# A change to a kernel

A Trainium2 kernel in raw Bass. Each change is traced through the code before it is run; then its result is given, and at the end why.

## The inputs

From the reference program:

~~~python
D_MODEL = 1024
BATCH = 1
SEQ = 512
DEPTH = 4
N_MIXERS = 3
SB_HEAD_DIM = 128
SB_HEADS = D_MODEL // SB_HEAD_DIM
DIFF_HALF_DIM = 128
DIFF_HEADS = D_MODEL // (2 * DIFF_HALF_DIM)
MEM_HEAD_DIM = 64
MEM_HEADS = 4
MEM_LEN = 256
MEM_WIDTH = MEM_HEADS * MEM_HEAD_DIM
MIX_WIDTH = D_MODEL
IN_WIDTH = 3 * MIX_WIDTH + MEM_WIDTH
OUT_IN_WIDTH = MIX_WIDTH + MEM_WIDTH
CONV_WIDTH = 3
D_FF = -(-8 * D_MODEL // (3 * 256)) * 256
BLOCK_Q = 128
N_DIFF = (DEPTH + 1) // 3
N_CONV = DEPTH // 3
NORM_EPS = 1e-6
HEAD_NORM_EPS = 1e-5
LAMBDA_STD = 0.1
DEPTH_2 = 1
D_A = D_MODEL
SGU_CHUNK = 128
SGU_GROUPS = 8
RWKV_HEAD = 64
D_B = D_MODEL
N_HEADS_B = D_B // RWKV_HEAD
LORA_W = _lora_dim(1.8, 0.5)
LORA_A = _lora_dim(1.8, 0.5)
LORA_G = _lora_dim(0.6, 0.8)
C_B = 3 * D_B + LORA_W + LORA_A + LORA_G
P_TOTAL = 2 * D_A + C_B + 2 * D_MODEL
D_FF_2 = 4 * D_MODEL
LN_EPS = 1e-5
GN_EPS = 64e-5
_first_inputs = second_inputs
_narrow_inputs = second_inputs
def setup_inputs(seed=0):
    out = dict(first_inputs(seed))
    for name, value in second_inputs(seed + 1).items():
        if name != "x":
            out[name + "_2"] = value
    return out
def setup_inputs(seed=0):
    import zlib
    import numpy as np
    out = dict(_drawn_inputs(seed))
    spreads = {}
    factors = {}
    for name, (base, spread) in spreads.items():
        noise = np.random.default_rng([zlib.crc32(name.encode()), seed]).standard_normal(out[name].shape)
        drawn = base * np.exp(spread * noise) if base else spread * noise
        out[name] = __import__('jax').numpy.asarray(drawn.astype(out[name].dtype))
    for name, factor in factors.items():
        out[name] = (out[name] * factor).astype(out[name].dtype)
    return out
~~~

## The kernel

This version passes the check below. Parts that the changes do not touch are left out, as marked.

~~~python
import math
from contextlib import ExitStack
import numpy as np
import concourse.bass as bass
from concourse import mybir
F32 = mybir.dt.float32
F32R = mybir.dt.float32r
ALU = mybir.AluOpType
ACT = mybir.ActivationFunctionType
AX = mybir.AxisListType
S_ = 512
D = 1024
# ... lines 13 to 57 left out
    def up(self, *keys, by=1):
        self.n += by
        for k in keys:
            self.value[k] = self.n
        return self.handle, by
    def at(self, key):
        return self.handle, self.value[key] if self.counted else 0
    def now(self):
        return self.handle, self.n
class Nothing:
    def then_inc(self, sem, by):
        return self
class Engine:
    def __init__(self, e):
        self.e, self.passed, self.table = e, {}, None
    def wait_ge(self, sem, value):
        if self.e is not None and self.passed.get(id(sem), 0) < value:
            self.passed[id(sem)] = value
            self.e.wait_ge(sem, value)
# ... lines 77 to 93 left out
    def tt(self, out, a, b, op):
        return self.e.tensor_tensor(out, a, b, op) if self.e else Nothing()
    def ts(self, out, a, s1, s2, op0, op1=None):
        if not self.e:
            return Nothing()
        return self.e.tensor_scalar(out, a, s1, s2, op0, op1) if op1 is not None else self.e.tensor_scalar(out, a, s1, None, op0)
# ... lines 100 to 128 left out
class Job:
    def __init__(self, name, W, l, c0, ncols, parts, post, width=256, form="T", ntok=4, norm=None, bank=None, needs=(), gives=(), arg=None, lat=0.0,
                 later=(), dve=0.69):
        self.name, self.W, self.l, self.c0, self.ncols, self.post = name, W, l, c0, ncols, post
# ... lines 133 to 145 left out
def job_steps(job, grain=2):
    out = []
    for cg in range(job.c0, job.c0 + job.ncols, job.width):
# ... lines 149 to 152 left out
        for pi, (k0, kc, src, a0) in enumerate(job.parts):
            for mi in range(tiles):
                for ka in range(0, kc, grain):
# ... lines 156 to 158 left out
                    out.append(Step("mm", job, cg, pi, mi, ka, kb, pe=cols * (kb - ka), group=(job.name, cg, pi), last=last,
                                    needs=job.needs if cg == job.c0 and pi == 0 else job.later if pi else (),
                                    lat=job.lat if end else 0.0, act=tiles / 2 * 1.75 if end and job.form == "N" else 1.05 if mi == 0 and ka == 0 and grain > 1 else 0.0,
                                    dve=1.25 if mi == 0 and ka == 0 and not end else job.dve * tiles if end and job.form == "T" else 0.0,
                                    gives=job.gives if end and cg + job.width >= job.c0 + job.ncols else ()))
    return out
def abreast(jobs):
    units = []
    for j in jobs:
        steps = job_steps(j)
        units.append([[s for s in steps if s.args[2] == pi] for pi in range(len(j.parts))])
    return [s for pi in range(max(len(u) for u in units)) for u in units if pi < len(u) for s in u[pi]]
def arrange(*chains, even=0):
    t, free, given, at, ready, holder, out = 0.0, [0.0] * 3, {}, [0] * len(chains), [0.0] * len(chains), None, []
    left = [sum(s.pe + s.lat for s in c) for c in chains]
    while any(i < len(c) for i, c in zip(at, chains)):
        best = None
        for n, c in enumerate(chains):
# ... lines 177 to 183 left out
            if best is None or rank < best:
# ... lines 185 to 206 left out
        out.append(s)
    return out
def stick_steps(l, heads, u):
    out = []
    for h in heads:
# ... lines 212 to 215 left out
        for b in range(3):
            out += [Step("stick_mask", l, h, u, b, far=0.0, wait=0.0, pool=(0.6, 1.1, 0.6)[b], needs=[("sigma", l, h, b)],
# ... lines 218 to 225 left out
def diff_steps(l, heads, u):
    out = []
    for h in heads:
# ... lines 229 to 237 left out
        out += [Step("diff_values", l, h, u, pe=4.4, lat=3.3, needs=[("turned", l, h, 0)] + ([("mem", l)] if h >= 2 else []), gives=[("free", l, h)]),
# ... lines 239 to 260 left out
def qkv_jobs(l):
    W, jobs = ("w_in", l), []
    a = [(0, KT, "a", 0)]
    jobs.append(Job(("mq", l), W, l, 3 * D, 256, a, "mq", norm=2 * l, gives=[("mq", l)], bank=[2, 3]))
    for g in range(4):
# ... lines 266 to 270 left out
        jobs.append(Job(("q", l, g), W, l, 256 * g, 256, a, "q", norm=2 * l, needs=scored, arg=g))
        jobs.append(Job(("k", l, g), W, l, D + 256 * g, 256, a, "k", norm=2 * l, arg=g))
        jobs.append(Job(("v", l, g), W, l, 2 * D + 256 * g, 256, a, "v", form="N", norm=2 * l, needs=free, arg=g, gives=[("qkv", l, g)]))
    return jobs
def conv_jobs(l):
    W, jobs = ("w_in", l), []
    a = [(0, KT, "a", 0)]
    jobs.append(Job(("mq", l), W, l, 3 * D, 256, a, "mq", norm=2 * l, gives=[("mq", l)]))
    for g in range(4):
        jobs.append(Job(("cc", l, g), W, l, D + 256 * g, 256, a, "conv_c", norm=2 * l, arg=g))
        jobs.append(Job(("ch", l, g), W, l, 2 * D + 256 * g, 256, a, "conv_h", norm=2 * l, arg=g))
        jobs.append(Job(("cb", l, g), W, l, 256 * g, 256, a, "conv_b", norm=2 * l, arg=g, needs=[("mem", l)] if g >= 2 else [],
                        gives=[("head", l, 2 * g), ("head", l, 2 * g + 1)]))
    return jobs
def ffn_jobs(l, W1, W2, chunks, up0, gate, up, last, norm, after):
    jobs, c, end = [], 0, sum(chunks[-1])
    a = [(0, KT, "a", 0)]
    for f0, n in chunks:
        while c < min(f0 + n + 2, end):
            if gate:
                jobs.append(Job((gate, l, c), W1, l, 128 * c, 256, a, gate, norm=norm, arg=c))
            jobs.append(Job((up, l, c), W1, l, up0 + 128 * c, 256, a, up, norm=norm, arg=c))
# ... lines 293 to 301 left out
        if last == "last":
            jobs.append(Job(("down", l, f0), W2, l, 0, D, parts, last if done else "tokens", width=512, form="W", arg=f0))
        else:
            jobs.append(Job(("down", l, f0), W2, l, 0, D, parts, last if done else "add", norm=after))
    return jobs
CHUNKS = [(0, 4), (4, 4), (8, 4), (12, 4), (16, 6)]
SEVEN = ("ffn_gate", "ffn_up")
# ... lines 309 to 312 left out
def ffn_steps(l):
    jobs = ffn_jobs(l, ("w_ffn_in", l), ("w_ffn_out", l), CHUNKS, FF, "ffn_gate", "ffn_up", "x", 2 * l + 1, 2 * l + 2 if l + 1 < DEPTH else 9)
    ups = {j.arg: j for j in jobs if j.post == "ffn_up"}
    gates = {j.arg: j for j in jobs if j.post == "ffn_gate"}
    downs = {f0: j for (f0, n), j in zip(CHUNKS, [j for j in jobs if j.name[0] == "down"])}
    first = abreast([gates[0], ups[0]])
    for job in (gates[2], ups[2]):
        first += seven_steps(job) if job.post in FIRST_SEVEN else job_steps(job)
    main = []
    for i, step in enumerate(first):
# ... lines 323 to 325 left out
        main.append(step)
    before = 0
    for f0, n in CHUNKS[1:]:
# ... lines 329 to 331 left out
        units, at = [side[i:i + len(side) // 4] for i in range(0, len(side), len(side) // 4)], 0
        for i in range(n):
            job = (gates, ups)[i % 2][f0 + i // 2 * 2]
            main += seven_steps(job) if job.post in SEVEN else job_steps(job)
            while at < -(-4 * (i + 1) // n):
                main += units[at]
                at += 1
        before = f0
# ... lines 340 to 376 left out
FORMS = (("A11", 0, 0, "X", ("B", 0, 0)), ("S1", 1, 0, "Y", ("T", 0)), ("A22", 2, None, "Z2", ("T", 3)), ("A12", 0, 1, "Z1", ("B", 1, 0)),
         ("S2", 1, 1, "X", ("T", 1)), ("S4", 3, 1, "Y", ("B", 1, 1)), ("S3", 3, 0, "X", ("T", 2)))
# ... lines 379 to 401 left out
def the_order():
    stages = []
    def stage(ring, *chains, even=0):
        stages.append((ring, arrange(*chains, even=even)))
    order_mem = [Step("load_mem")]
# ... lines 407 to 411 left out
    load = [Step("begin", lat=17.0), Step("turn_rows", pe=0.35, lat=1.0, gives=["rows"])] + [Step("load_x", k, pe=0.45, lat=1.5) for k in range(KT + 1)]
    stage([0, 1, 2, 3], load, order_mem[:9] + [Step("mem_norm")] + order_mem[9:] + [Step("mem_lambda", needs=["rows"])])
    stage([0], [Step("mem_first")])
    for l in range(DEPTH):
# ... lines 416 to 426 left out
        stages.append((ring, both[:cut]))
        stages.append(([0, 1, 2, 3, 4, 5], both[cut:]))
        stages.append(([0, 1, 2, 3], ffn_steps(l)))
# ... lines 430 to 446 left out
    for i, job in enumerate(held_jobs()):
# ... lines 448 to 468 left out
    order, plan, unit, bank = [], Plan(), {}, {}
    for ring, steps in stages:
        turn, later, soon = 0, [], []
        for s in steps:
            if s.name not in ("norm", "first_mean", "mem_norm"):
                order += later
                later = []
            if s.name in ("mm", "smm"):
                order += [e for n, e in soon if n <= 0]
                soon = [(n - 1, e) for n, e in soon if n > 0]
            if s.name == "smm":
                job, i, ja, jb = s.args
                if i == 0 and ja == 0:
                    unit[job.name] = plan.seven(job)
                    bank[job.name] = [ring[(turn + x) % len(ring)] for x in range(2)]
                    turn += 2
                u, (P, Q) = unit[job.name], bank[job.name]
                if ja == 0:
                    order += {0: [("split_high", u + 3), ("split_low", u + 2)], 1: [("split_low", u + 3)], 4: [("split_high", u + 4)],
                              5: [("split_high", u + 5), ("split_low", u + 4)], 6: [("split_high", u + 6), ("split_low", u + 5)]}.get(i, [])
                order.append(("smm", job, i, ja, jb, u, P, Q))
                if jb == 4 and i in SNAPS:
                    order.append(("snap", job, SNAPS[i], P, Q))
                if jb == 4 and i >= 5:
                    h = i - 5
                    if h == 0:
                        later = [("s_sum", job, h, P)]
                    else:
                        soon.append((1, ("s_sum", job, h, Q)))
                    soon += [(1 + 2 * h, ("s_act", job, h)), (3 + 2 * h, ("s_low", job, h))]
                continue
            if s.name != "mm":
                order.append((s.name,) + s.args)
                continue
            job, cg, pi, mi, ka, kb = s.args
            key = (job.name, cg, pi)
            if key not in unit:
                k0, kc = job.parts[pi][:2]
                unit[key] = plan.plain(job.W, k0, kc, cg, job.width, s.side)
                order += [("split_high", unit[key] + AHEAD), ("split_low", unit[key] + AHEAD - 1)]
            tile = (job.name, cg, mi // 2 if job.form == "N" else mi)
            if tile not in bank:
                if job.bank is None:
                    bank[tile] = ring[turn % len(ring)]
                    turn += 1
                else:
                    bank[tile] = job.bank[tile[2]]
            order.append(("mm", job, cg, pi, mi, ka, kb, unit[key], bank[tile]))
            if pi == len(job.parts) - 1 and kb == job.parts[pi][1] and (job.form != "N" or mi % 2):
                later = [("evict", job, cg, tile[2], bank[tile])]
        order += later + [e for n, e in soon]
    out = []
    summed = set()
    for e in order:
        u = e[1] if e[0] in ("split_high", "split_low") and e[1] < len(plan.units) else None
        first = u is not None and plan.units[u].kind == "A11 A12"
        if e[0] == "smm" and e[2] == SUM_AT and e[3] == 0:
            x = next((x for x in range(e[5] + 4, min(e[5] + 6, len(plan.units))) if plan.units[x].kind == "A11 A12"), None)
            if x is not None:
                out.append(("combine", x, 0))
                summed.add(x)
        if first and e[0] == "split_high" and u not in summed:
            out.append(("combine", u, 0))
        out.append(e)
        if u is not None and plan.units[u].kind == "A22" and e[0] == "split_low":
            out.append(("combine", u - 2, 1))
    return out, plan
class Load:
    def __init__(self, W, k0, kc, c0, width, slot, after):
        self.W, self.k0, self.kc, self.c0, self.width, self.slot, self.after = W, k0, kc, c0, width, slot, after
class Unit:
    def __init__(self, kind, n, loads):
        self.kind, self.n, self.loads = kind, n, loads
class Plan:
    def __init__(self):
        self.units, self.loads, self.next, self.freed_by, self.last_side, self.last_sums = [], [], 0, {}, {}, {}
        self.before_sums = None
    def load(self, W, k0, kc, c0, width, slot, until):
        after = self.freed_by.get(slot)
        if slot == SIDE and W[1] not in self.last_side:
            after = ("side", W[1])
        self.freed_by[slot] = until
        self.loads.append(Load(W, k0, kc, c0, width, slot, after))
        return len(self.loads) - 1
    def plain(self, W, k0, kc, c0, width, side):
        u, slot = len(self.units), SIDE if side else self.next
        if not side:
            self.next = (self.next + 1) % NSLOT
        self.units.append(Unit("plain", kc * width, [self.load(W, k0, kc, c0, width, slot, u)]))
        self.units[u].width = width
        if side:
            self.last_side[W[1]] = u
        return u
    def seven(self, job):
        u = len(self.units)
        self.next = (self.next + self.next % 2) % NSLOT
        loads = [self.load(job.W, 4 * x, 4, job.c0, 256, self.next + x, u + 3) for x in range(2)]
        self.next = (self.next + 2) % NSLOT
        self.units += [Unit(kind, n, loads) for kind, n in (("A11 A12", USZ), ("S1 S2", USZ), ("A22", USZ // 2), ("S3 S4", USZ))]
        self.units[u].norm = job.norm
        self.units[u].sums_before = self.before_sums
        self.last_sums[job.norm] = self.before_sums = u + 1
        return u
GAIN = {**{2 * l: 8 * l for l in range(DEPTH)}, **{2 * l + 1: 32 + 8 * l for l in range(DEPTH)}, 9: 224, 10: 192, 11: None}
ROOT = 232
LN_W, LN_B = 208, 216
BY_TOKEN = (0, 2, 6)
SUMS_LATER = 3
STICK = [(0, 0), (1, 0), (2, 0), (1, 384)]
DIAG = [0, 512, 1024, 896]
FLAT = [(0, 0, 512), (1, 512, 512), (2, 1024, 256)]
class Semaphores:
    def __init__(self, new):
        self.all = []
        def t(name):
            self.all.append(Tally(new(name)))
            return self.all[-1]
        self.ident_in, self.rows_in, self.mem_in, self.const_in = t("ident_in"), t("rows_in"), t("mem_in"), t("const_in")
        self.gain_in, self.tables_in, self.more_rows_in = t("gain_in"), t("tables_in"), t("more_rows_in")
        self.x_in = [t(f"x_in{q}") for q in range(4)]
        self.weights_in = [t(f"weights_in{s}") for s in range(NSLOT + 1)]
        self.kv_out, self.kv_in = [t(f"kv_out{l}") for l in range(DEPTH)], t("kv_in")
        self.x_spill, self.x_back, self.sgu_w_in, self.sgu_in = t("x_spill"), t("x_back"), t("sgu_w_in"), t("sgu_in")
        self.out, self.last_in = t("out"), t("last_in")
        self.held_out = [t(f"held_out{i}") for i in range(2)]
        self.held_in, self.gate_in = [t(f"held_in{i}") for i in range(2)], [t(f"gate_in{i}") for i in range(4)]
        self.v_in, self.scan_in = [t(f"v_in{q}") for q in range(4)], t("scan_in")
# ... lines 596 to 599 left out
        self.act_evict, self.act_attn, self.act_value, self.act_turn = t("act_evict"), t("act_attn"), t("act_value"), t("act_turn")
        self.rw_act = [t(f"rw_act{u}") for u in range(2)]
        self.weight_lo, self.norm_lo, self.evict, self.operand_lo = t("weight_lo"), t("norm_lo"), t("evict"), t("operand_lo")
        self.dve_attn, self.dve_value = t("dve_attn"), t("dve_value")
        self.rw_dve = [t(f"rw_dve{u}") for u in range(2)]
        self.snap, self.combine, self.t_in, self.t_sum, self.t_high, self.t_low = (
            t("snap"), t("combine"), t("t_in"), t("t_sum"), t("t_high"), t("t_low"))
        self.zeros, self.square_sum, self.gated, self.diagonal = t("zeros"), t("square_sum"), t("gated"), t("diagonal")
# ... lines 608 to 610 left out
class Kernel:
    def __init__(self, d, m, P, sems, order, plan):
        self.d, self.m, self.P, self.S, self.order, self.plan = d, m, P, sems, order, plan
# ... lines 614 to 635 left out
    def weights(self, u):
        x = self.plan.units[u]
        return [self.m[y][u % NSLOT][:, 0:x.n].rearrange("p (k n) -> p k n", n=x.width) for y in ("hi", "lo")]
    def seven_weights(self, u, i):
        x = self.plan.units[u]
        a = [self.m[y][u % NSLOT][:, 0:x.n] for y in ("hi", "lo")]
        if x.kind == "A22":
            return [y.rearrange("p (j n) -> p j n", n=128) for y in a]
        return [y.rearrange("p (j a n) -> p j a n", a=2, n=128)[:, :, i, :] for y in a]
    def raw_pair(self, u):
        s = self.plan.loads[self.plan.units[u].loads[0]].slot
        return self.m["raw"][:, s * USZ:(s + 2) * USZ].rearrange("p (j n) -> p j n", n=512)
    def source(self, u):
        x = self.plan.units[u]
        if x.kind == "plain":
            s = self.plan.loads[x.loads[0]].slot
            return (self.m["raw_side"][:, 0:x.n] if s == SIDE else self.m["raw"][:, s * USZ:s * USZ + x.n])
        if x.kind == "S1 S2":
            return self.m["sums"][:, :, :, :].rearrange("p j a n -> p (j a n)")
        r = self.raw_pair(u)
        if x.kind == "A11 A12":
            return r.rearrange("p j (a n) -> p j a n", a=2)[:, :, :, 0:128]
        return r[:, :, 384:512] if x.kind == "A22" else r[:, :, 128:384]
    def split(self, u, y):
        x, a = self.plan.units[u], self.m[y][u % NSLOT]
        a = a[:, 0:x.n]
        if x.kind == "A11 A12":
            return a.rearrange("p (j a n) -> p j a n", a=2, n=128)
        if x.kind in ("A22", "S3 S4"):
            return a.rearrange("p (j n) -> p j n", j=4)
        return a
    def landed(self, e, u):
        for i in self.plan.units[u].loads:
            e.wait_ge(*self.S.weights_in[self.plan.loads[i].slot].at(i))
# ... lines 670 to 672 left out
def tensor_program(e, K):
    m, P, S, c = K.m, K.P, K.S, K.c
# ... lines 675 to 681 left out
    def load_mem():
# ... lines 683 to 701 left out
    def load_x(k):
# ... lines 703 to 711 left out
    def mm(job, cg, pi, mi, ka, kb, u, b):
# ... lines 713 to 720 left out
        if kb == kc and mi == (job.width // 128 if job.form == "T" else job.ntok) - 1:
            signals.append(("unit", u))
# ... lines 723 to 750 left out
        if last_part and kb == kc and (job.form != "N" or mi % 2):
            tile = mi // 2 if job.form == "N" else mi
            signals.append((job.name, cg, tile))
# ... lines 754 to 756 left out
    def smm(job, i, ja, jb, u, p, q):
        _, group, a, place, (kind, *x) = FORMS[i]
# ... lines 759 to 768 left out
        for j in range(ja, jb):
            if kind == "B":
# ... lines 771 to 856 left out
    def stick_scores(l, h, u):
# ... lines 858 to 860 left out
        for i, done in ((3, 0), (2, None), (0, 1), (1, 2)):
            b, o = STICK[3 - i]
            t = e.mm(P[:, B + b, o:o + 128 * i + 128], m["q"][:, qi, 128 * i:128 * i + 128], m["k"][:, qi, 0:128 * i + 128], True, True, True)
            if done is not None:
# ... lines 865 to 905 left out
    def diff_values(l, h, u):
# ... lines 907 to 955 left out
    def rw_decay(p, u):
        e.wait_ge(*S.rw_dve[u].at((p, "rk")))
        take(3 * u + 1)
        e.mm(bank(3 * u + 1), K.const(K_BONES), m["rw"][u]["S2"], True, True).then_inc(*S.rw_product[u].up((p, "bonus")))
        rw_free(u, 1, S.rw_dve[u], (p, "bonus"))
    def rw_turn(p, u, n):
        A = m["rw"][u]
        e.wait_ge(*S.rw_dve[u].at((p, ("KR0", "nb", "kd")[n])))
        if n:
            j = (2, 0)[n - 1]
            take(3 * u + j)
            turn(3 * u + j, (A["aa"], A["S2"])[n - 1], (p, "turn", n), u)
# ... lines 968 to 979 left out
    def rw_gram(p, u, n):
        A, js = m["rw"][u], ((2, 1), (0, 2))[n]
        src = (A["aa"], A["S2"])[n]
# ... lines 983 to 1019 left out
    def rw_level_a(p, u, n):
# ... lines 1021 to 1024 left out
        across(u, plain((A["cs"], A["S1"])[n % 2]), turned(A["k"]), False).then_inc(*S.rw_product[u].up((p, "U", n)))
# ... lines 1026 to 1127 left out
    def rw_chain(p, u, ck):
        A = m["rw"][u]
        hs, cs, before = [slice(64 * h, 64 * h + 64) for h in range(2)], slice(64 * ck, 64 * ck + 64), slice(64 * ck - 64, 64 * ck)
# ... lines 1131 to 1133 left out
        if ck < 7:
            for hr in hs:
                t = e.mm(P[hr, 3 * u + 2, 0:64], A["aa"][hr, cs], A["S1"][hr, before], True, True, True)
# ... lines 1137 to 1139 left out
        for hr in hs:
            t = e.mm(P[hr, 3 * u, cs], A["S1"][hr, before], A["KR"][hr, 1, cs], True, True, True)
# ... lines 1142 to 1185 left out
    todo = dict(load_mem=load_mem, turn_rows=turn_rows, load_x=load_x, norm=norm, first_mean=first_mean, mem_norm=mem_norm,
                mem_lambda=mem_lambda, mem_scores=mem_scores, mem_turn=mem_turn, mem_values=mem_values, stick_scores=stick_scores, stick_turn=stick_turn, stick_values=stick_values,
                diff_scores=diff_scores, diff_turn=diff_turn, diff_values=diff_values, diff_mean=diff_mean,
# ... lines 1189 to 1192 left out
    for name, *args in K.order:
        if name in todo:
            todo[name](*args)
def scalar_program(e, K):
    m, P, S, c, v, st = K.m, K.P, K.S, K.c, K.v, K.st
# ... lines 1198 to 1200 left out
    def split_high(u):
        if u >= len(K.plan.units):
            return
        K.landed(e, u)
        kind = K.plan.units[u].kind
        if kind == "S1 S2":
            e.wait_ge(*S.combine.at((u - 1, "S2")))
        elif kind == "S3 S4":
            e.wait_ge(*S.combine.at((u - 3, "S4")))
# ... lines 1210 to 1212 left out
    def snap(job, what, p, q):
# ... lines 1214 to 1220 left out
        if what == "u2":
            snapped.append(job.name)
        e.act(out, place, ACT.Copy).then_inc(*S.snap.up((job.name, what)))
    def s_act(job, h):
        key = (job.name, job.c0, h)
        if job.post == "ffn_gate":
            w = m["scr"][:, h, :]
            e.wait_ge(*S.evict.at(key))
            e.act(w, w, ACT.Silu).then_inc(*S.act_turn.up(key))
        else:
            f = job.arg + h
            e.wait_ge(*S.evict.at(("y",) + key))
            e.act(m["bH"][:, ring_slot(job.l, f), :], m["scr"][:, 2 + h, :], ACT.Copy).then_inc(*S.act_turn.up(key))
# ... lines 1234 to 1247 left out
    def norm_tile(n, k):
# ... lines 1249 to 1256 left out
        if gc is not None and k:
            high()
        e.wait_ge(*S.evict.at(("x", n, k)))
        if k == 0 and n - 1 in K.plan.last_sums:
            e.wait_ge(*S.weight_lo.at(K.plan.last_sums[n - 1]))
# ... lines 1262 to 1265 left out
        else:
            if k > 2:
                e.wait_ge(*S.square_sum.at((n, k - 2)))
            e.act((m["sq"][:, :], m["scr"][:, 3, :])[k % 2], x, ACT.Square, scale).then_inc(*S.square.up((n, k)))
        if gc is not None and not k:
# ... lines 1271 to 1275 left out
    def load_mem():
# ... lines 1277 to 1297 left out
    def load_x(k):
# ... lines 1299 to 1301 left out
    def rsqrt(key, out, mean, j=0):
# ... lines 1303 to 1306 left out
    def norm(n):
        rsqrt(n, m["R"][:, :], bank(7), 5 if n == 9 else 0)
# ... lines 1309 to 1324 left out
    def evict(job, cg, tile, b):
        o, key, post = bank(b), (job.name, cg, tile), job.post
        mt = (cg - (0 if job.post in ("add", "x") else job.c0)) // 128 + tile
# ... lines 1328 to 1368 left out
        elif post == "ffn_gate":
            w = m["scr"][:, tile, :]
            e.wait_ge(*S.evict.at(key))
            e.act(w, w, ACT.Silu).then_inc(*S.act_turn.up(key))
        elif post in ("ffn_up", "ffn2"):
            f = job.arg + tile
            e.wait_ge(*S.evict.at(("y",) + key))
            e.act(m["bH"][:, ring_slot(job.l, f), :], m["scr"][:, 2 + tile, :], ACT.Copy).then_inc(*S.act_turn.up(key))
        elif post == "lora":
# ... lines 1378 to 1381 left out
            tmp = m["rw"][k % 2][("S1", "S1", "S2")[k]][0:n]
# ... lines 1383 to 1393 left out
        elif post == "last":
# ... lines 1395 to 1399 left out
            e.act(m["scr"][:, q, :], x, ACT.Square, accum=st[:, 8 + 4 * j + q:9 + 4 * j + q]).then_inc(*S.act_turn.up(("square sum", j, q)))
# ... lines 1401 to 1469 left out
    def diff_values(l, h, u):
# ... lines 1471 to 1510 left out
    def rw_norm(p, u):
        A, mine = m["rw"][u], S.rw_act[u]
        e.wait_ge(*S.rw_dve[u].at((p, "kk_norm")))
        e.act(A["S1"], A["S1"], ACT.Ln, 2.0 ** 20, eps(3)).then_inc(*mine.up())
        e.wait_ge(*mine.now())
        e.act(A["S1"], A["S1"], ACT.Exp, -0.5, eps(4)).then_inc(*mine.up((p, "kk_inv")))
    def rw_decay(p, u):
# ... lines 1518 to 1521 left out
        e.act(A["S1"], A["cs"], ACT.Exp).then_inc(*mine.up((p, "e1")))
        e.wait_ge(*S.rw_dve[u].at((p, "bonus")))
        e.act(A["S2"], A["cs"], ACT.Exp, -1.0).then_inc(*mine.up((p, "e2")))
# ... lines 1525 to 1581 left out
    def load_gate(i):
        e.wait_ge(*S.gate_in[i % 4].at(i))
        e.act(m["scr"][:, i % 4, :], m["scr"][:, i % 4, :], ACT.Sigmoid).then_inc(*S.act_turn.up(("gate", i)))
# ... lines 1585 to 1604 left out
    def turn_x(k):
        e.wait_ge(*S.turned.at(("x by token", k)))
        for q in range(4):
            t = e.act(m["xt"][q][:, 128 * k:128 * k + 128], P[:, 4 + k % 2, 128 * q:128 * q + 128], ACT.Copy)
        t.then_inc(*S.act_evict.up(("x by token", k)))
    todo = dict(load_mem=load_mem, load_x=load_x, norm=norm, mem_norm=mem_norm, mem_lambda=mem_lambda, mem_scores=mem_scores, mem_turn=mem_turn,
                mem_values=mem_values, stick_sigma=stick_sigma, stick_turn=stick_turn, stick_values=stick_values,
                diff_scores=diff_scores, diff_turn=diff_turn, diff_values=diff_values, diff_mean=diff_mean, first_mean=first_mean,
                lora_tail=lora_tail, rw_lora=rw_lora, rw_unit=rw_unit, rw_norm=rw_norm, rw_decay=rw_decay, rw_turn=rw_turn,
                rw_level_a=rw_level_a, rw_init=rw_init, rw_solve=rw_solve, rw_known=rw_known, rw_chain=rw_chain, rw_out=rw_out, rw_root=rw_root,
                rw_store=rw_store, sgu_gelu=sgu_gelu, first_gates=first_gates,
                sgu_inverse=sgu_inverse, sgu_norm=sgu_norm, sgu_mix=sgu_mix, turn_x=turn_x, split_high=split_high, evict=evict,
                snap=snap, s_act=s_act, t_in=t_in, t_high=t_high)
    for name, *args in K.order:
        if name in todo:
            todo[name](*args)
def vector_program(e, K):
    m, P, S, c, v, st = K.m, K.P, K.S, K.c, K.v, K.st
    bank = K.bank
    written = {}
    lam0 = 0.8 - 0.6 * math.exp(-0.3)
    def split_low(u):
        if u >= len(K.plan.units) or u < AHEAD and u < S.weight_lo.n:
            return
        e.wait_ge(*S.weight_hi.at(u))
        e.tt(K.split(u, "lo"), K.source(u), K.split(u, "hi").bitcast(F32), ALU.subtract).then_inc(*S.weight_lo.up(u))
    def combine(u, part):
        r, s = K.raw_pair(u), m["sums"]
        A11, A21, A12, A22 = [r[:, :, 128 * i:128 * i + 128] for i in range(4)]
        S1, S2 = s[:, :, 0, :], s[:, :, 1, :]
        if part == 0:
            K.landed(e, u)
            e.wait_ge(*S.meansq.at(K.plan.units[u].norm))
            if K.plan.units[u].sums_before is not None:
                e.wait_ge(*S.weight_lo.at(K.plan.units[u].sums_before))
            e.tt(S1, A21, A22, ALU.add).then_inc(*S.combine.up((u, "S1")))
            e.wait_ge(*S.combine.now())
            e.tt(S2, S1, A11, ALU.subtract).then_inc(*S.combine.up((u, "S2")))
            e.tt(A21, A11, A21, ALU.subtract).then_inc(*S.combine.up((u, "S3")))
        else:
            e.wait_ge(*S.combine.at((u, "S2")))
            e.wait_ge(*S.weight_lo.at(u))
            e.tt(A12, A12, S2, ALU.subtract).then_inc(*S.combine.up((u, "S4")))
    def s_sum(job, h, b):
        key = (job.name, job.c0, h)
        w, y = m["scr"][:, h, :], m["scr"][:, 2 + h, :]
        o = w if job.post == "ffn_gate" else y
        o2 = o.rearrange("p (a n) -> p a n", a=2)
        e.wait_ge(*S.product.at(("seven", job.name, 5 + h)))
        e.wait_ge(*S.snap.at((job.name, "u2")))
        if h == 0:
            t = e.tt(o2, m["kept"][:, 0], P[:, b, :].rearrange("p (a n) -> p a n", a=2), ALU.add)
        else:
            t = e.tt(o2, m["kept2"][:, :, :], P[:, b, 0:256].unsqueeze(1).to_broadcast([128, 2, 256]), ALU.add)
        t.then_inc(*S.evict.up(("sum", job.name, h)))
        e.wait_ge(*S.evict.now())
        if job.post == "ffn_gate":
            e.wait_ge(*S.rstd.at(job.norm))
# ... lines 1663 to 1668 stand in the diff
        return ("ffn_gate", job.l, job.arg), 128 * job.arg, h
    def s_low(job, h):
        if job.post == "ffn_up":
            f = job.arg + h
            e.wait_ge(*S.act_turn.at((job.name, job.c0, h)))
            e.tt(m["bL"][:, ring_slot(job.l, f), :], m["scr"][:, 2 + h, :], m["bH"][:, ring_slot(job.l, f), :].bitcast(F32), ALU.subtract
                 ).then_inc(*S.operand_lo.up(("b", job.l, f)))
    def t_sum(n, j):
        a, t, x, k = m["ta"][j % 2], m["tt"][j % 2], m["x"], 2 * j + 1
        B11, B12, x21, x22, g = a[:, 0:256], a[:, 256:512], x[:, k, 0:256], x[:, k, 256:512], v[:, GAIN[n] + k:GAIN[n] + k + 1]
        e.wait_ge(*S.evict.at(("x", n, k)))
        e.wait_ge(*S.t_in.at((n, j)))
        if j >= 2:
            e.wait_ge(*S.t_low.at((n, j - 2)))
        e.tt(t[:, 0, :], B12, B11, ALU.subtract).then_inc(*S.evict.up())
        e.stt(t[:, 2, :], x22, g, B12, ALU.mult, ALU.subtract)
        e.wait_ge(*S.evict.now())
        e.stt(t[:, 1, :], x22, g, t[:, 0, :], ALU.mult, ALU.subtract).then_inc(*S.evict.up())
        e.wait_ge(*S.evict.now())
        e.stt(t[:, 3, :], x21, g, t[:, 1, :], ALU.mult, ALU.subtract).then_inc(*S.t_sum.up((n, j)))
    def t_low(n, j):
        e.wait_ge(*S.t_high.at((n, j)))
        e.tt(m["tL"][j][:, :, :], m["tt"][j % 2][:, :, :], m["tH"][j][:, :, :].bitcast(F32), ALU.subtract).then_inc(*S.t_low.up((n, j)))
    def norm_low(n, k):
        gc = GAIN[n]
        if gc is not None:
            e.wait_ge(*S.norm_hi.at((n, k)))
            e.stt(m["aL"][:, k, :], m["x"][:, k, :], v[:, gc + k:gc + k + 1], m["aH"][:, k, :].bitcast(F32), ALU.mult, ALU.subtract
                  ).then_inc(*S.norm_lo.up((n, k)))
    def load_mem():
        e.wait_ge(*S.turned.at("gain"))
        e.cp(v[:, 88:96], P[:, 3, 0:8]).then_inc(*S.evict.up("gain"))
        split_low(0)
        for k in range(KT):
            e.wait_ge(*S.norm_hi.at(("mem", k)))
            e.wait_ge(*S.square.at(("mem", k)))
            e.stt(m["memL"][:, k, :], P[:, k, 0:256], v[:, 88 + k:89 + k], m["memH"][:, k, :].bitcast(F32), ALU.mult, ALU.subtract
                  ).then_inc(*S.norm_lo.up(("mem", k)))
            if k == 4:
                split_low(1)
        split_low(2)
    def turn_rows():
        e.wait_ge(*S.turned.at("rows"))
        e.cp(v[:, 0:88], P[:, 6, 0:88])
        e.cp(v[:, 96:384], P[:, 6, 96:384]).then_inc(*S.evict.up("rows"))
        e.wait_ge(*S.evict.now())
        e.tt(st[:, 0:1], v[:, 104:105], v[:, 105:106], ALU.mult)
        e.tt(st[:, 1:2], v[:, 106:107], v[:, 107:108], ALU.mult)
        e.tt(v[:, GAIN[9]:GAIN[9] + 8], v[:, 96:104], v[:, 128:136], ALU.mult).then_inc(*S.evict.up("final gain"))
        e.tt(v[:, ROOT:ROOT + 8], v[:, 96:104], v[:, 96:104], ALU.mult).then_inc(*S.evict.up("lambda"))
    def load_x(k):
        if k < KT:
            e.wait_ge(*S.turned.at(("x", k)))
            e.cp(m["x"][:, k, :], bank(4 + k % 2)).then_inc(*S.evict.up(("x", 0, k)))
            written[k] = ("x", 0, k)
        if k:
            norm_low(0, k - 1)
    def mem_lambda():
        e.wait_ge(*S.const_in.at(0))
        e.wait_ge(*S.rstd.at("lambda"))
# ... lines 1729 to 1732 left out
    def evict(job, cg, tile, b):
        o, key, post, R = bank(b), (job.name, cg, tile), job.post, m["R"][:, :]
        mt = (cg - (0 if job.post in ("add", "x") else job.c0)) // 128 + tile
# ... lines 1736 to 1743 left out
        elif post in ("add", "x"):
# ... lines 1745 to 1765 left out
        elif post in ("tokens", "last"):
# ... lines 1767 to 1781 left out
        elif post == "mq":
# ... lines 1783 to 1787 left out
            e.tt(m["mq"][:, mt, :], o, R, ALU.mult).then_inc(*S.evict.up(key))
        elif post in ("q", "k"):
            e.wait_ge(*S.rstd.at(job.norm))
            e.stt(m[post][:, 2 * (job.arg % 2) + tile, :], o, 128 ** -0.5 if post == "q" else 1.0, R, ALU.mult, ALU.mult
                  ).then_inc(*S.evict.up(key))
        elif post == "conv_c":
            e.wait_ge(*S.rstd.at(job.norm))
            e.tt(m["cc"][:, tile, :], o, R, ALU.mult).then_inc(*S.evict.up(key))
        elif post == "conv_h":
            ch, u, y, g = 2 * job.arg + tile, m["cu"][:, tile, :], m["cy"][:, tile, :], job.arg
            e.wait_ge(*S.gated.at((("cc", job.l, g), D + 256 * g, tile)))
# ... lines 1799 to 1807 left out
        elif post == "conv_b":
            ch, y, g = 2 * job.arg + tile, m["cy"][:, tile, :], job.arg
            e.wait_ge(*S.gated.at((("ch", job.l, g), 2 * D + 256 * g, tile)))
# ... lines 1811 to 1813 left out
        elif post == "ffn_gate":
            e.wait_ge(*S.rstd.at(job.norm))
            e.tt(m["scr"][:, tile, :], o, R, ALU.mult).then_inc(*S.evict.up(key))
        elif post in ("ffn_up", "ffn2"):
            w, y, f = m["scr"][:, tile, :], m["scr"][:, 2 + tile, :], job.arg + tile
            if post == "ffn_up":
                e.wait_ge(*S.gated.at((("ffn_gate", job.l, job.arg), 128 * job.arg, tile)))
                e.tt(y, o, w, ALU.mult).then_inc(*S.evict.up(key, ("y",) + key))
            else:
                e.wait_ge(*S.rstd.at(job.norm))
                e.tt(w, o, R, ALU.mult).then_inc(*S.evict.up(key))
# ... lines 1825 to 1829 left out
        elif post == "lora":
            k = job.arg + tile
            n = 32 if k == 2 else 128
            out, tmp = m["rw"][0]["S0"][0:n] if k == 2 else m["lx"][0:n, k, :], m["rw"][k % 2][("S1", "S1", "S2")[k]][0:n]
            e.wait_ge(*S.rstd.at(9))
            e.tt(tmp, o[0:n], R[0:n], ALU.mult).then_inc(*S.evict.up(key))
# ... lines 1836 to 1838 left out
        elif post == "shift":
            name, j, p, u = job.arg
            A = m["rw"][u]
            tmp = A["S1" if j == 1 else "S2"]
            e.wait_ge(*S.rstd.at(9))
            e.tt(tmp, o, R, ALU.mult).then_inc(*S.evict.up(key))
# ... lines 1845 to 1849 left out
        elif post == "held":
            i = job.arg + (cg - job.c0) // 128 + tile
            e.wait_ge(*S.rstd.at(9))
            e.wait_ge(*S.held_out[i % 2].at(i - 2))
            e.tt(m["hold"][i % 2], o, R, ALU.mult).then_inc(*S.evict.up(key))
        elif post == "mix_b":
            i = 2 * job.arg + tile
            e.wait_ge(*S.act_turn.at(("gate", i)))
            e.tt(m["mixed"][:, i, :], o, m["scr"][:, i % 4, :], ALU.mult).then_inc(*S.evict.up(key))
        elif post == "mix_a":
            k = 2 * job.arg + tile
            y, w = m["mixed"][:, k, :], m["scr"][:, k % 4, :]
            e.wait_ge(*S.act_turn.at(("gate", 8 + k)))
# ... lines 1863 to 1970 left out
    def rw_norm(p, u):
        A, mine = m["rw"][u], S.rw_dve[u]
        e.wait_ge(*S.rw_product[u].at((p, "kk2")))
        e.ts(A["S1"], bank(3 * u), 1e-24, None, ALU.max).then_inc(*mine.up((p, "kk_norm")))
    def rw_key(p, u):
        A, mine = m["rw"][u], S.rw_dve[u]
        e.wait_ge(*S.rw_act[u].at((p, "kk_inv")))
        e.tt(A["kk"], A["kk"], A["S1"], ALU.mult).then_inc(*mine.up((p, "unit")))
        e.wait_ge(*S.rw_act[u].at((p, "aa")))
        e.wait_ge(*mine.now())
        e.ts(A["S1"], A["aa"], 1.0, K.vec(4, p), ALU.subtract, ALU.mult).then_inc(*mine.up())
        e.wait_ge(*mine.now())
        e.stt(A["k"], A["S1"], 1.0, A["k"], ALU.add, ALU.mult).then_inc(*mine.up((p, "k")))
    def rw_bonus(p, u):
# ... lines 1985 to 1987 left out
        e.stt(A["S2"], A["r"], K.vec(5, p), A["k"], ALU.mult, ALU.mult).then_inc(*mine.up((p, "rk")))
# ... lines 1989 to 2003 left out
    def rw_scale(p, u, n):
        A, mine = m["rw"][u], S.rw_dve[u]
        chunks = A["S1"].rearrange("p (n t) -> p n t", t=64)
        if n:
            e.tt(A["S2"], A["k"], A["S2"], ALU.mult).then_inc(*mine.up((p, "kd")))
            return
        e.wait_ge(*S.rw_act[u].at((p, "e1")))
        e.tt(A["KR"][:, 1, :], A["r"], A["S1"], ALU.mult)
# ... lines 2012 to 2015 left out
        e.tt(A["aa"], A["aa"], A["S2"], ALU.mult).then_inc(*mine.up((p, "nb")))
# ... lines 2017 to 2035 left out
    def rw_first(p, u):
# ... lines 2037 to 2043 left out
        level_mask(u, A["S1"], 1).then_inc(*mine.up((p, "X", 1)))
# ... lines 2045 to 2047 left out
    def rw_level_a(p, u, n):
        A = m["rw"][u]
        if n < 5:
# ... lines 2051 to 2054 left out
            level_mask(u, (A["cs"], A["S1"])[(n + 1) % 2], n + 1).then_inc(*S.rw_dve[u].up((p, "X", n + 1)))
# ... lines 2056 to 2077 left out
    def rw_known(p, u):
        A, mine = m["rw"][u], S.rw_dve[u]
        e.wait_ge(*S.rw_product[u].at((p, "BQ")))
        for x in range(2):
            decay = A["dc"].rearrange("p (q x) -> p x q", x=2)[:, x, 0:4 - x].unsqueeze(2).to_broadcast([128, 4 - x, 64])
            e.tt(by_parity(A["S1"])[:, x, 0:4 - x, :], q8(P[:, 3 * u + x, 0:256])[:, 0:4 - x, :], decay, ALU.mult
                 ).then_inc(*mine.up((p, "B", x), *[(p, "S", 1)] * x))
    def rw_chain(p, u, ck):
        A, S_ = m["rw"][u], m["rw"][u]["S1"][:, 64 * ck:64 * ck + 64]
# ... lines 2087 to 2114 left out
        up = c[:, K_UP:K_UP + 128].unsqueeze(1).to_broadcast([128, 4, 128])
# ... lines 2116 to 2152 left out
        if g:
            sgu_low(g - 1)
        if g == KT - 1:
            sgu_low(g)
    def sgu_low(g):
        e.wait_ge(*S.act_turn.at(("sgu", g)))
        e.tt(m["aL"][:, g, :], (m["acc"], m["sq"])[g % 2][:, :], m["aH"][:, g, :].bitcast(F32), ALU.subtract
             ).then_inc(*S.operand_lo.up(("sgu", "s", g)))
    todo = dict(load_mem=load_mem, turn_rows=turn_rows, load_x=load_x, mem_lambda=mem_lambda, mem_scores=mem_scores, mem_probs=mem_probs,
                mem_values=mem_values, stick_weights=stick_weights, stick_values=stick_values, diff_scores=diff_scores,
                diff_probs=diff_probs, diff_mean=diff_mean, first_end=first_end, lora_tail=lora_tail, rw_lora=rw_lora, rw_unit=rw_unit,
                rw_norm=rw_norm, rw_key=rw_key, rw_bonus=rw_bonus, rw_centre=rw_centre, rw_decay=rw_decay, rw_scale=rw_scale, rw_gram=rw_gram, rw_first=rw_first, rw_level_a=rw_level_a, rw_level_z=rw_level_z,
                rw_level_b=rw_level_b, rw_level_c=rw_level_c, rw_solve=rw_solve, rw_transfer=rw_transfer,
                rw_known=rw_known, rw_chain=rw_chain, rw_out=rw_out, rw_end=rw_end, rw_store=rw_store, sgu_turn=sgu_turn, sgu_stats=sgu_stats,
                sgu_shift=sgu_shift, sgu_sums=sgu_sums, sgu_mix=sgu_mix, split_low=split_low, evict=evict,
                combine=combine, s_sum=s_sum, s_low=s_low, t_sum=t_sum, t_low=t_low)
    for name, *args in K.order:
        if name in todo:
            todo[name](*args)
def pool_program(e, K):
    m, S = K.m, K.S
    R = m["R"][:, :]
    def square_sum(n, k, acc, sq):
        e.wait_ge(*S.square.at((n, k)))
        if k > 1:
            e.wait_ge(*S.square_sum.at((n, k - 1)))
        e.tt(acc, acc, sq, ALU.add).then_inc(*S.square_sum.up((n, k)))
    def load_mem():
        e.memset(m["rows"][:, :, :], 0.0).then_inc(*S.zeros.up("rows"))
        for k in range(1, KT):
            square_sum("mem", k, m["memT"][:, 0, :], m["memT"][:, k, :])
    def load_x(k):
        if 0 < k < KT:
            square_sum(0, k, m["acc"][:, :], (m["sq"][:, :], m["scr"][:, 3, :])[k % 2])
    def evict(job, cg, tile, b):
        key, post = (job.name, cg, tile), job.post
        mt = (cg - (0 if job.post in ("add", "x") else job.c0)) // 128 + tile
        if post == "x" and job.norm == SUMS_LATER:
            if mt == KT - 1:
                e.wait_ge(*S.norm_lo.at((job.norm, mt)))
                for k in range(1, 5):
                    square_sum(job.norm, k, m["acc"][:, :], m["squares"][k])
                e.wait_ge(*S.evict.at("last squares"))
                e.wait_ge(*S.square_sum.at((job.norm, 4)))
                e.tt(m["acc"][:, :], m["acc"][:, :], m["squares"][5], ALU.add).then_inc(*S.square_sum.up((job.norm, KT - 1)))
        elif post == "x" and mt:
            square_sum(job.norm, mt, m["acc"][:, :], (m["sq"][:, :], m["scr"][:, 3, :])[mt % 2])
            if job.norm == 9:
                square_sum("plain", mt, m["plain"][:, :], m["psq"][:, mt % 2, :])
        elif post == "ffn_gate":
            w = m["scr"][:, tile, :]
            e.wait_ge(*S.act_turn.at(key))
            e.tt(w, w, R, ALU.mult).then_inc(*S.gated.up(key))
        elif post == "conv_c":
            w = m["cc"][:, tile, :]
            e.wait_ge(*S.evict.at(key))
            e.tt(w, w, R, ALU.mult).then_inc(*S.gated.up(key))
        elif post == "conv_h":
# ... lines 2211 to 2221 stand in the diff
        e.tt(sq[:, 0, :], sq[:, 0, :], sq[:, 1, :], ALU.add).then_inc(*S.square_sum.up(("head", l, h)))
    def stick_mask(l, h, u, n):
        b, cols = FLAT[n][0], ((384,), (768, 896), (1152,))[n]
        for name, A, fill in (("rest", m["sP"][u], 1.0), ("sigma", m["sA"][u], 0.0)):
            e.wait_ge(*S.act_attn.at((name, l, h, b)))
# ... lines 2227 to 2233 stand in the diff
def sync_program(e, K):
    m, d, S = K.m, K.d, K.S
    freed = {}
    for i, load in enumerate(K.plan.loads):
        freed.setdefault(load.after, []).append(i)
    def fetch(i):
        x = K.plan.loads[i]
        s, n, w = x.slot, x.kc * x.width, x.width
        if s == SIDE and x.after == ("side", x.W[1]):
            e.wait_ge(*S.attended.at(("mem_values", x.W[1], 3)))
        elif x.after is not None:
            e.wait_ge(*S.weight_lo.at(x.after))
        raw = m["raw_side"][:, 0:n] if s == SIDE else m["raw"][:, s * USZ:s * USZ + n]
        e.dma(raw.rearrange("p (k n) -> p k n", n=w),
              d[x.W[0]][x.W[1], x.k0 * 128:(x.k0 + x.kc) * 128, x.c0:x.c0 + w].rearrange("(k p) n -> p k n", p=128)
              ).then_inc(*S.weights_in[s].up(i, by=16))
    def split_low(u):
        if u > 2:
            for i in freed.get(u, []):
                fetch(i)
    def fetch_side(l):
        for i in freed.get(("side", l), []):
            fetch(i)
    def norm(n):
        if n % 2 == 0 and 0 < n < 2 * DEPTH:
            e.wait_ge(*S.weight_lo.at(K.plan.last_side[n // 2 - 1]))
            reload(n // 2)
    def load_mem():
        xs = d["x"][0].rearrange("(t p) d -> p t d", p=128)
        e.dma(m["c"][:, 0:128], d["const"][:, 0:128]).then_inc(*S.ident_in.up(0, by=16))
        e.dma(m["memn"][:, :, :], d["mem"][0].rearrange("(t p) d -> p t d", p=128)).then_inc(*S.mem_in.up(0, by=16))
        fetch(0)
        fetch(1)
        e.dma(m["c"][:, 128:K_LH], d["const"][:, 128:K_LH]).then_inc(*S.const_in.up(by=16))
        e.dma(m["c"][:, K_EPS:K_END], d["const"][:, K_EPS:K_END]).then_inc(*S.const_in.up(0, by=16))
        fetch(2)
        fetch(3)
        e.wait_ge(*S.zeros.at("rows"))
        for j in range(2):
            put_row(e, K, S.more_rows_in, 2, 32 * j, d["shift_b_2"][0, j, 0:26 * 128])
            put_row(e, K, S.more_rows_in, 2, 32 * j + 26, d["shift_b_2"][0, j, 26 * 128:3360], 32)
        for i, src in ((0, d["g_mix_2"][0]), (8, d["g_ffn_2"][0]), (9, d["g_final_2"]), (10, d["sgu_ln_w_2"][0]),
                       (11, d["sgu_ln_b_2"][0])):
            put_row(e, K, S.more_rows_in, 1, 8 * i, src)
        for q in range(4):
            e.dma(m["xn"][:, q, :], xs[:, q, :]).then_inc(*S.x_in[q].up(0, by=16))
            if q % 2:
                fetch(4 + q // 2)
        e.dma(m["c"][:, K_LH:K_EPS], d["const"][:, K_LH:K_EPS]).then_inc(*S.tables_in.up(0, by=16))
        fetch(6)
    def mem_store(l):
        e.wait_ge(*S.evict.at((("memk", l), 0, 1)))
        e.wait_ge(*S.act_evict.at((("memv", l), 256, 0)))
        e.dma(d["kv"][l], m["kvs"][:, l % 2, :]).then_inc(*S.kv_out[l].up(0, by=16))
    def reload(l):
        e.dma(m["kv"][:, :, :].rearrange("p a n -> p (a n)"), d["kv"][l]).then_inc(*S.kv_in.up(l, by=16))
    def mem_first():
        for l in range(DEPTH):
# ... lines 2292 to 2310 left out
    def evict(job, cg, tile, b):
# ... lines 2312 to 2316 left out
        elif job.post == "held":
            i = job.arg + (cg - job.c0) // 128 + tile
# ... lines 2319 to 2340 left out
    def load_gate(i):
# ... lines 2342 to 2352 left out
        e.dma(m["scr"][:, i % 4, :], d["held"][8 + i]).then_inc(*S.gate_in[i % 4].up(i, by=16))
# ... lines 2354 to 2378 left out
    todo = dict(load_mem=load_mem, mem_store=mem_store, mem_first=mem_first, norm=norm, fetch_side=fetch_side, first_store=first_store,
                rw_begin=rw_begin, evict=evict, load_v=load_v, first_u=first_u, load_gates=load_gates, sgu_load=sgu_load,
                sgu_mix=sgu_mix, load_x_back=load_x_back, last_gain=last_gain, finish=finish, split_low=split_low)
    for name, *args in K.order:
        if name in todo:
            todo[name](*args)
def memory_map(nc):
    pos = [(int(nc.sbuf_base) + 63) // 64 * 64]
    m = {}
    def at(name, shape, dt=F32, off=None):
        n = 4 * int(np.prod(shape))
        o = pos[0] if off is None else off
        if off is None:
            pos[0] += (n + 63) // 64 * 64
        m[name] = nc.alloc_sbuf_tensor_at(name, [128] + list(shape), dt, offset=o)
        return o
# ... lines 2395 to 2409 left out
    at("R", [S_])
# ... lines 2411 to 2413 left out
    at("scr", [4, S_])
# ... lines 2415 to 2445 left out
    m["squares"] = [None, m["sq"][:, :], m["scr"][:, 3, :]] + [m["squares"][:, j, :] for j in range(5)]
# ... lines 2447 to 2466 left out
        at(n, sh, dt, off=r[0])
# ... lines 2468 to 2475 left out
    for u in range(2):
        rows, (nat, LG, WU) = m[f"rw_rows{u}"], ((2, 6, 0), (0, 4, 8))[u]
        rw = dict(nat=rows[:, nat:nat + 4, :], LG=rows[:, LG:LG + 4, :].rearrange("p (n h) (q f) -> p n h q f", h=2, f=128), WU=rows[:, WU:WU + 2, :])
        for n, sh in (("S0", [S_]), ("S1", [S_]), ("S2", [S_]), ("r", [S_]), ("k", [S_]), ("v", [S_]), ("aa", [S_]), ("kk", [S_]),
# ... lines 2480 to 2482 left out
        m["rw"].append(rw)
    m["lwX"] = []
    for u in range(2):
        at(f"lwX{u}", [128], F32R, off=ex + 10240 + 512 * u)
        m["lwX"].append(m[f"lwX{u}"])
# ... lines 2488 to 2502 left out
def second_order_program(nc, d):
    m = memory_map(nc)
    order, plan = the_order()
    with ExitStack() as ctx:
        psum = ctx.enter_context(nc.psum_tensor("P", [128, 8, 512], F32))
        S = Semaphores(lambda name: ctx.enter_context(nc.semaphore(name)))
        K = Kernel(d, m, psum, S, order, plan)
# ... lines 2510 to 2532 left out
def kernel(**inputs):
# ... lines 2534 to 2537 left out
    for name in _INS:
        a = np.ascontiguousarray(inputs[name])
        arrays[f"in_{name}_dram"] = a
        d[name] = nc.dram_tensor(f"in_{name}_dram", a.shape, mybir.dt.from_np(a.dtype), kind="ExternalInput").ap()
    c = constants()
    arrays["const_dram"] = c
    d["const"] = nc.dram_tensor("const_dram", c.shape, F32, kind="ExternalInput").ap()
    d["spill"] = nc.dram_tensor("spill_dram", (128, KT * S_), F32, kind="Internal").ap()
    d["held_v"] = nc.dram_tensor("held_v_dram", (128, 4, D), F32, kind="Internal").ap()
    d["held"] = nc.dram_tensor("held_dram", (24, 128, S_), F32, kind="Internal").ap()
    d["kv"] = nc.dram_tensor("kv_dram", (DEPTH, 128, 1024), F32, kind="Internal").ap()
    d["out"] = nc.dram_tensor("out_dram", (1, S_, D), F32, kind="ExternalOutput").ap()
# ... lines 2550 to 2552 left out
~~~

## The check

Each version is built for the chip and then run in the instruction-level simulator with its race detector on. The run must end, and the outputs must be finite and agree with the reference within bounds. A version can fail by a data race, a semaphore race, a deadlock, NaN or inf, wrong values, a read of memory that it has not written, or a refusal by the build. The simulator fills memory that was never written with NaN and refuses most reads of bytes that still belong to an earlier tile. The race detector takes semaphore waits and drains, with what follows from them, as order. Queue order serves between TensorE's matmuls and transposes, except in the row-tile case below; on another engine it does not order a compute instruction's write after an earlier compute instruction's read, whatever the distance. It also counts as data races, when nothing orders them, two engines on one PSUM bank and 32-partition quadrant, reads included; two matmuls from different row tiles of one tiling mode into one bank and quadrant; and two Pool instructions in which different Q7 cores both read or both write the same 16 partitions, the cores being counted from each operand's start partition. A wait on an engine's compute instruction covers its earlier compute instructions. Most reads of SBUF or PSUM bytes last written under another tensor's name are refused, padding included.

## Change 1, to the kernel above

~~~diff
--- before.py
+++ after.py
@@ -1663,6 +1663,8 @@
             e.tt(w, w, m["R"][:, :], ALU.mult).then_inc(*S.evict.up(key))
         else:
             gate = gate_key(job, h)
+            e.wait_ge(*S.act_turn.at(gate))
+            e.tt(w, w, m["R"][:, :], ALU.mult).then_inc(*S.gated.up(gate))
             e.wait_ge(*S.gated.at(gate))
             e.tt(y, y, w, ALU.mult).then_inc(*S.evict.up(("y",) + key))
     def gate_key(job, h):
@@ -2211,11 +2213,6 @@
             y = m["cy"][:, tile, :]
             e.wait_ge(*S.dve_attn.at(("conv", job.l, 2 * job.arg + tile)))
             e.tt(y, y, R, ALU.mult).then_inc(*S.gated.up(key))
-    def s_act(job, h):
-        if job.post == "ffn_gate":
-            key, w = (job.name, job.c0, h), m["scr"][:, h, :]
-            e.wait_ge(*S.act_turn.at(key))
-            e.tt(w, w, R, ALU.mult).then_inc(*S.gated.up(key))
     def diff_values(l, h, u):
         sq = m["dT"][u]
         e.wait_ge(*S.act_attn.at(("squared", l, h)))
@@ -2227,7 +2224,7 @@
             for k in cols:
                 t = e.below(A[:, k:k + 128], fill)
             t.then_inc(*S.diagonal.up((name, l, h, b)))
-    todo = dict(load_mem=load_mem, load_x=load_x, evict=evict, diff_values=diff_values, stick_mask=stick_mask, s_act=s_act)
+    todo = dict(load_mem=load_mem, load_x=load_x, evict=evict, diff_values=diff_values, stick_mask=stick_mask)
     for name, *args in K.order:
         if name in todo:
             todo[name](*args)
~~~

### Trace

1. Hunks. (a) In Vector's `s_sum`, branch `else` (`ffn_up`): adds a wait on `S.act_turn` at `gate`, a multiply of `w` = `m["scr"][:, h, :]` by `m["R"]`, and `S.gated.up(gate)`; the old wait on `gated` stays. (b) Pool's `s_act` is removed, with its wait on `act_turn`, its multiply of `scr` h, and its `gated` increment. (c) Pool's `todo` loses `s_act`.

2. Are the keys right? `gate_key` returns `("ffn_gate", job.l, job.arg), 128 * job.arg, h`. Scalar's `s_act` signals `S.act_turn.up(key)` with `(job.name, job.c0, h)`. The gate job has name `(gate, l, c)` and c0 = `128 * c`, so the two are equal. The key exists.

3. Is the new operand legal and written? `scr` and `R` are both SBUF, fp32, [128, 512], starting at partition 0, and the multiply is an ordinary two-input Vector operation. Scalar's Silu wrote `scr` h in place and the new wait covers that. `R` is already waited for in the gate's own `s_sum` by `e.wait_ge(*S.rstd.at(job.norm))`. Vector's following `tt(y, y, w)` reads `w` behind a wait on `gated`, a semaphore wait, which the Trainium skill's VectorE page names among the things that remove a stale read after a write on one engine. The data side closes.

4. Who increments `gated` now? Pool still does: `evict` for `ffn_gate` has `e.tt(w, w, R, ALU.mult).then_inc(*S.gated.up(key))`, and `conv_c` and `conv_h` likewise. Vector now does too, in `s_sum`. What value does each key get?

5. The counter is `self.n += by` and `self.value[k] = self.n`, one `n` per semaphore, and `at` returns `self.value[key]`. The numbers therefore follow the order in which Python calls `up`. Each engine's program runs the whole list, `for name, *args in K.order:`, before it returns. All Vector calls are thus numbered as one block and all Pool calls as another, whatever the order in time on the chip. Lines 2510 to 2532, which call the programs, are left out, so both orders are traced.

6. Counts. The plain gates: `first = abreast([gates[0], ups[0]])` uses `job_steps`, so gate 0 goes through `evict` in each of 4 layers, 2 tiles each: 8 Pool increments at least. The conv layer adds 4 groups x 2 tiles x 2 posts = 16. Pool total M is at least 24. Seven-form jobs: `SEVEN = ("ffn_gate", "ffn_up")`, chunks 4, 8 and 12 give 2 ups each and chunk 16 gives 3, so 9 ups x 2 halves = 18 per layer, N = 72 at least. Whether job 2 is seven-form lies in the omitted `FIRST_SEVEN`; it moves 2 per layer from M to N or back.

7. Vector numbered first. Its keys take 1..N and Pool's start at N + 1 = 73 or more. Layer 0, up 0, tile 0: Vector's `evict` waits `S.gated.at((("ffn_gate", job.l, job.arg), 128 * job.arg, tile))`, value at least 73. No seven-form up precedes it in `ffn_steps`, so Vector has added 0. Pool has added at most the 2 for gate 0, plus 16 if the conv layer were layer 0. 18 never reaches 73; Vector's queue stops, and Pool's later multiplies wait on Vector's `evict` or on Scalar fed by it. If the conv layer did come first, Vector's conv waits stop even earlier.

8. Pool numbered first. Pool's keys take 1..M. Gate 0 waits are met. The first seven-form up in layer 0: Vector increments once and then waits for M + 1. With job 2 seven-form, M = 24 and the value present is at most 2 + 16 + 1 = 19 against 25. With job 2 plain, M = 32 and it is at most 4 + 16 + 1 = 21 against 33. The missing increments belong to layers 1 to 3, which need Vector to proceed. It stops as well.

9. Could this surface as a semaphore race instead? Vector and Pool increments on `gated` would be mixed for waits in later layers, but in step 7 the unmet wait comes before any Vector increment. In step 8 the first Vector wait after the mixing is already unreachable. The stall is met first.

10. Removed block: Pool's wait on `act_turn` goes with its only use, and no other Pool instruction leaned on it visibly. `scr` reuse by later gates is ordered on Vector and Scalar; nothing further changes the verdict.

11. Ranking: the unreachable `gated` value is certain under either numbering and arises in layer 0's first feed-forward chunks, or earlier. The possible semaphore race ranks below it. Forecast: the kernel hangs with Vector waiting on `gated` for ever.

Verdict before the run: it deadlocks (chance of passing: 3 in 100).

### Result

The version deadlocked.

~~~text
DeadlockException: Deadlock detected!
simulate(): machine quiescent with 12 timeline(s) still parked — deadlock:
  Core 0: ACT waits for DVE, DVE waits for PL, PL waits for ACT.
  Core 0: ACT is stuck at I-25540 (Activation, kernel.py:90): evict (Sem160) is 66 and must be >= 67. DVE I-30384 (TensorTensor, kernel.py:95) would add 1, but DVE is stuck at it; 831 more instructions would add to it.
  Core 0: DVE is stuck at I-30384 (TensorTensor, kernel.py:95): gated (Sem174) is 2 and must be >= 73. PL I-36713 (TensorTensor, kernel.py:95) would add 1, but PL is stuck at it; 101 more instructions would add to it. What other engines have yet to add would bring it only to 32, and what DVE would add comes after this wait.
  Core 0: PL is stuck at I-36713 (TensorTensor, kernel.py:95): act_turn (Sem155) is 2 and must be >= 5. ACT I-25540 (Activation, kernel.py:90) would add 1
~~~

## Trying a fix

Step 7 found it: DVE holds `gated` at 2 against 73, so N is 72, and all remaining non-DVE increments reach only M = 32. Repair needs a Vector-owned count for `s_sum`'s multiply; `evict` already orders that function's sum, leaving `gated` wholly to Pool.

~~~diff
--- before.py
+++ after.py
@@ -1665,6 +1665,6 @@
             gate = gate_key(job, h)
             e.wait_ge(*S.act_turn.at(gate))
-            e.tt(w, w, m["R"][:, :], ALU.mult).then_inc(*S.gated.up(gate))
-            e.wait_ge(*S.gated.at(gate))
+            e.tt(w, w, m["R"][:, :], ALU.mult).then_inc(*S.evict.up())
+            e.wait_ge(*S.evict.now())
             e.tt(y, y, w, ALU.mult).then_inc(*S.evict.up(("y",) + key))
     def gate_key(job, h):
~~~

Pool alone numbers `gated` again, so plain gates and conv keys are reachable. Vector's second multiply waits for its own preceding increment of `evict`, and later `evict` keys shift consistently. The multiply remains on Vector, after Silu. The total rises by 72. A left-out wait on a seven-form `gated` key, or a reuse of `scr` that leaned on Pool's removed instruction, is the remaining risk; both look unlikely. Chance of passing: 88 in 100.

The patched version passed the check.

The run confirms that the stall is gone and that the kernel agrees with the reference; it was not run on a chip. The patch cures the fault: `gated` is again incremented by Pool at every printed place, and the one added wait stands between a write and a read of `w` that need it. Nothing of the change is given up. Another Vector-only counter, such as a new one, would also serve.

## Why change 1 failed

The rule is in the code: `self.n += by` and `self.value[k] = self.n` number keys in the order Python calls `up`, one engine's whole program after another. Before the change, every printed increment of `gated` came from Pool, so the numbers followed Pool's own queue and each wait could be met. A chip would hang too, since the unreachable value is in the instruction; that is not run.

The trace in hindsight. The forecast was right, and by the real cause. Step 5 found the numbering rule and step 7 decided the case; both hold. Step 6 left job 2 open because `FIRST_SEVEN` is not printed; the total of 32 (16 conv, 8 for gate 0, 8 for gate 2) settles that job 2 is plain. Steps 7 and 8 covered both numbering orders because the program calls are left out; the result settles that Vector is numbered first, so step 8 did not arise. The semaphore race of step 9 was not met, and the patched version has no mixed increments on `gated` in its printed lines.

To carry over. When an increment moves to another engine on a counter whose wait values are assigned while the programs are written out, recount every key's number in program-generation order and compare it with what can have been added before each wait.
